# A change to a kernel

A Trainium2 kernel in Tile for eight cores. Each change is traced through the code before it is run; then its result is given, and at the end why.

## The inputs

From the reference program:

~~~python
D_MODEL = 2048
BATCH = 1
SEQ = 1024
DEPTH = 1
D_MIX = D_MODEL
POOL_WIDTH = D_MIX // 2
SSM_WIDTH = D_MIX - POOL_WIDTH
POOL_WINDOWS = (2, 4, 8, 16)
N_POOL_GROUPS = len(POOL_WINDOWS)
POOL_GROUP = POOL_WIDTH // N_POOL_GROUPS
SSM_GROUP = 16
N_SSM_GROUPS = SSM_WIDTH // SSM_GROUP
SSM_STATE = 64
PLE_DIM = 256
EPS = 1e-6
DT_MIN = 1e-3
DT_MAX = 1e-1
A_RE_MAX = -1e-4
kernel_name = "hybrid_pool_s5_parallel_heads"
_drawn_inputs = setup_float32
def setup_float32(seed: int = 0) -> dict:
    key = jax.random.key(0)
    ks = jax.random.split(key, 20)
    f32 = jnp.float32
    n = lambda k, shape, s: jax.random.normal(k, shape, f32) * s
    x = jax.random.normal(ks[0], (BATCH, SEQ, D_MODEL), f32)
    p = jax.random.normal(ks[1], (DEPTH, BATCH, SEQ, PLE_DIM), f32)
    norm_gain = 1.0 + n(ks[2], (DEPTH, D_MODEL), 0.02)
    w_in = n(ks[3], (DEPTH, D_MODEL, 2 * D_MIX), D_MODEL ** -0.5)
    w_pool = n(ks[4], (DEPTH, N_POOL_GROUPS, POOL_GROUP, POOL_GROUP), POOL_GROUP ** -0.5)
    pool_scale = 1.0 + n(ks[5], (DEPTH, POOL_WIDTH), 0.02)
    a_re = -0.5 + n(ks[6], (DEPTH, N_SSM_GROUPS, SSM_STATE), 0.01)
    a_im = (math.pi * jnp.arange(SSM_STATE, dtype=f32))[None, None, :] + n(
        ks[7], (DEPTH, N_SSM_GROUPS, SSM_STATE), 0.01)
    log_dt = jax.random.uniform(ks[8], (DEPTH, N_SSM_GROUPS), f32,
                                math.log(DT_MIN), math.log(DT_MAX))
    b_scale = (2.0 * SSM_GROUP) ** -0.5
    b_re = n(ks[9], (DEPTH, N_SSM_GROUPS, SSM_STATE, SSM_GROUP), b_scale)
    b_im = n(ks[10], (DEPTH, N_SSM_GROUPS, SSM_STATE, SSM_GROUP), b_scale)
    c_scale = SSM_STATE ** -0.5
    c_re = n(ks[11], (DEPTH, N_SSM_GROUPS, SSM_GROUP, SSM_STATE), c_scale)
    c_im = n(ks[12], (DEPTH, N_SSM_GROUPS, SSM_GROUP, SSM_STATE), c_scale)
    d_skip = n(ks[13], (DEPTH, SSM_WIDTH), 1.0)
    w_glu = n(ks[14], (DEPTH, SSM_WIDTH, 2 * SSM_WIDTH), SSM_WIDTH ** -0.5)
    w_out = n(ks[15], (DEPTH, D_MIX, D_MODEL), D_MIX ** -0.5)
    w_ple = n(ks[16], (DEPTH, PLE_DIM, D_MODEL), PLE_DIM ** -0.5)
    w_ple_gate = n(ks[17], (DEPTH, D_MODEL, D_MODEL), D_MODEL ** -0.5)
    final_gain = 1.0 + n(ks[18], (D_MODEL,), 0.02)
    return {"x": x, "p": p, "norm_gain": norm_gain, "w_in": w_in, "w_pool": w_pool,
            "pool_scale": pool_scale, "a_re": a_re, "a_im": a_im, "log_dt": log_dt,
            "b_re": b_re, "b_im": b_im, "c_re": c_re, "c_im": c_im, "d_skip": d_skip,
            "w_glu": w_glu, "w_out": w_out, "w_ple": w_ple, "w_ple_gate": w_ple_gate,
            "final_gain": final_gain}
def setup_float32(seed=0):
    import zlib
    import numpy as np
    out = dict(_drawn_inputs(seed))
    spreads = {}
    factors = {'norm_gain': 5.666,
     'pool_scale': 22.026,
     'a_re': 64.0,
     'a_im': 41.92,
     'log_dt': 42.184,
     'b_re': 58.896,
     'b_im': 58.88,
     'c_re': 59.28,
     'c_im': 58.264,
     'final_gain': 8.054,
     'p': 7.946,
     'w_ple': 7.938,
     'w_ple_gate': 8.0}
    for name, (base, spread) in spreads.items():
        noise = np.random.default_rng([zlib.crc32(name.encode()), seed]).standard_normal(out[name].shape)
        drawn = base * np.exp(spread * noise) if base else spread * noise
        out[name] = __import__('jax').numpy.asarray(drawn.astype(out[name].dtype))
    for name, factor in factors.items():
        out[name] = (out[name] * factor).astype(out[name].dtype)
    return out
def setup_inputs():
    return {k: jnp.asarray(v).astype(jnp.bfloat16) for k, v in setup_float32(0).items()}
~~~

## The kernel

This version passes the check below.

~~~python
import math
import numpy as np
from concourse import mybir, bass
from concourse.masks import make_identity
from concourse.libnrt import CoreAddress, get_dma_mask_from_physical, logical_to_physical_core_id
BF = mybir.dt.bfloat16
F32 = mybir.dt.float32
ACT = mybir.ActivationFunctionType
OP = mybir.AluOpType
RG = [list(range(8))]
ALL8 = ("core_a", "core_b", "hbm")
P = 128
MAGIC = 12582912.0
TWO_PI = 2.0 * math.pi
def input_shard_spec():
    return {
        "x": (None, ALL8, None),
        "p": (None, None, ALL8, None),
        "w_pool": (None, ("core_a", "core_b"), None, "hbm"),
        "pool_scale": (None, ALL8),
        "a_re": (None, ALL8, None),
        "a_im": (None, ALL8, None),
        "log_dt": (None, ALL8),
        "b_re": (None, ALL8, None, None),
        "b_im": (None, ALL8, None, None),
        "c_re": (None, ALL8, None, None),
        "c_im": (None, ALL8, None, None),
        "d_skip": (None, ALL8),
        "w_out": (None, None, ALL8),
        "w_ple": (None, None, ALL8),
        "w_ple_gate": (None, None, ALL8),
        "final_gain": (ALL8,),
    }
KEEP = {"w_ssm", "w_sg", "w_pg", "w_gl", "w_pe", "w_g", "w_p", "E1", "E2", "WV", "WS", "TB", "cosR", "sinR", "dec",
        "fg", "tab", "psc_raw", "ident", "mhalf", "F1", "Rk", "dk", "id16", "wpl", "p_sb", "us", "ut", "U", "zb", "zc", "xT0", "xT1", "sgs"}
def _core_table():
    t = np.zeros((8, 32), np.float32)
    for r in range(8):
        w = 2 << (r // 2)
        t[r, 0] = 1.0 / w
        for i in range(16):
            t[r, 1 + i] = w / min(i + 1, w)
    return t
def _split(v):
    c1 = np.float32(np.frombuffer(np.uint32(np.float32(v).view(np.uint32) & 0xFFFF0000).tobytes(), np.float32)[0])
    r = v - float(c1)
    c2 = np.float32(np.frombuffer(np.uint32(np.float32(r).view(np.uint32) & 0xFFFF0000).tobytes(), np.float32)[0])
    c3 = np.float32(r - float(c2))
    return float(c1), float(c2), float(c3)
def kernel(tc, ins, outs):
    nc = tc.nc
    out = outs[0]
    V, S, G, T, D = nc.vector, nc.scalar, nc.gpsimd, nc.tensor, nc.sync
    from contextlib import ExitStack
    with ExitStack() as es, ExitStack() as es2, ExitStack() as es3:
        pool = es.enter_context(tc.tile_pool(name="sb", bufs=1))
        ps = es.enter_context(tc.tile_pool(name="ps", bufs=1, space=bass.MemoryType.PSUM))
        cur = [pool]
        def sb(shape, dt, name, **kw):
            return (cur[0] if name not in KEEP else pool).tile(shape, dt, name=name, **kw)
        def acc(name):
            return ps.tile([P, 1024], F32, name=name, tag="acc", bufs=2)
        def sm(name, shape=None, dt=F32):
            return ps.tile(shape or [P, 512], dt, name=name, tag="sm", bufs=4)
        hn = [sb([P, 8, 512], BF, f"hn{q}") for q in range(4)]
        pT = sb([P, 2, 8, 128], BF, "pT")
        xc = sb([P, 8, 256], BF, "xc")
        gall = [sb([P, 8, 8, 128], BF, "gall")]
        yaall = [sb([P, 8, 512], BF, f"yaall{h}") for h in range(2)]
        yball = [sb([P, 8, 512], BF, f"yball{h}") for h in range(2)]
        u_ex = sb([P, 1024], BF, "u_ex")
        hall = hn
        fin = [yaall[0], yball[0], yaall[1], yball[1]]
        fsa = sb([P, 4, 9, 2], F32, "fsa")
        fsm = [fsa[:, q] for q in range(4)]
        shared = [*hn, pT, xc, *gall, *yaall, *yball, fsa, u_ex]
        early = ExitStack()
        cur[0] = early.enter_context(tc.tile_pool(name="early", bufs=1))
        es2.enter_context(tc.manual_schedule())
        V.memset(fsa[:], 1.0)
        V.memset(fsa[:, :, 8, :], 1e-6)
        SYNC = mybir.DependencyInfo(mybir.DependencyClass.Sync, mybir.DependencyReason.DATA)
        x_sb = sb([P, 2048], BF, "x_sb")
        for lo, hi in ((0, 1280), (1280, 2048)):
            D.dma_start(out=x_sb[:, lo:hi], in_=ins["x"][0, :, lo:hi])
        ident = sb([P, P], BF, "ident")
        make_identity(nc, ident[:])
        mhalf = sb([P, 1], F32, "mhalf")
        G.memset(mhalf[:], -0.5)
        cc = es3.enter_context(tc.collective(replica_groups=RG, shared_outs=[t[:] for t in shared], sems=25))
        sems = list(cc.sems)
        one = sb([P, 1], F32, "one")
        V.memset(one[:], 1.0)
        dummy = sb([P, 1], F32, "dummy")
        S.activation(dummy[:], one[:], ACT.Exp)
        pidS = D.partition_id()
        w_in = ins["w_in"]
        def wslice(pid, blk, n, lo=0, nk=16):
            return w_in[0, lo * P:(lo + nk) * P, bass.ds(pid * 128 + blk * 1024, n)].rearrange("(k p) c -> p k c", p=P)
        ldt = sb([P, 8], BF, "ldt")
        S.dma_start(out=ldt[:], in_=ins["log_dt"][0, :].partition_broadcast(P))
        a_raw = sb([8, 2, 2, 64], BF, "a_raw")
        for i, nm in enumerate(("a_re", "a_im")):
            S.dma_start(out=a_raw[:, i, :, :], in_=ins[nm][0, :, :].unsqueeze(1).to_broadcast([8, 2, 64]))
        gn_raw = sb([16, 128], BF, "gn_raw")
        S.dma_start(out=gn_raw[:], in_=ins["norm_gain"][0, :].rearrange("(k p) -> k p", p=P))
        w_ssm = sb([P, 16, 128], BF, "w_ssm", tag="wB")
        w_sg = sb([P, 16, 128], BF, "w_sg")
        def wload(w, blk, lo, n, after=None):
            ld = D.dma_start(out=w[:, lo:lo + n], in_=wslice(pidS, blk, 128, lo=lo, nk=n))
            if after is not None:
                tc.add_manual_dep(ld.ins, after.ins.name, SYNC)
        wload(w_ssm, 2, 0, 8)
        wload(w_sg, 3, 0, 8)
        c_raw = sb([P, 2, 2, 64], BF, "c_raw")
        b_raw = sb([P, 2, 8, 16], BF, "b_raw")
        for i, nm in enumerate(("c_re", "c_im")):
            D.dma_start(out=c_raw[:, i, :, :], in_=ins[nm][0, :, :, :].rearrange("g c n -> (g c) n").unsqueeze(1).to_broadcast([P, 2, 64]))
        for i, nm in enumerate(("b_re", "b_im")):
            for h in range(2):
                D.dma_start(out=b_raw[h * 64:(h + 1) * 64, i, :, :], in_=ins[nm][0, :, :, :].rearrange("g n c -> n g c"))
        dsk = sb([16, 8], BF, "dsk")
        D.dma_start(out=dsk[:], in_=ins["d_skip"][0, :].rearrange("(g c) -> c g", c=16))
        id16 = sb([16, 16], F32, "id16")
        TB = sb([P, 8, 128], BF, "TB")
        def bcast(dst, src, sem, pat="R p f -> S p R f", a2a=False, wait=True, **kw):
            k = {"rearrange": pat} if a2a else {"repeat": pat}
            return cc.remote_dma_broadcast_einops(dst, src, remote_sem=sem, **k, **kw)
        ss = sb([P, 5], F32, "ss")
        V.memset(ss[:, 4:5], 1e-6)
        junk = sb([P, 640], BF, "junk", tag="ta")
        junk2 = sb([P, 640], BF, "junk2", tag="tb")
        dt = sb([P, 8], F32, "dt")
        r2048 = 1.0 / math.sqrt(2048.0)
        for i, lo, n in ((0, 0, 640), (2, 1280, 384)):
            S.activation(junk[:, 0:n], x_sb[:, lo:lo + n], ACT.Square, scale=r2048, accum_out=ss[:, i:i + 1])
            half = x_sb[:, lo + n:lo + 2 * n]
            V.scalar_tensor_tensor(junk2[:, 0:n], half, 1.0 / 2048, half, OP.mult, OP.mult, accum_out=ss[:, i + 1:i + 2])
        S.activation(dt[:], ldt[:], ACT.Exp)
        aps = sm("aps", [P, 2, 8], BF)
        for i in range(2):
            T.transpose(aps[:, i, :], a_raw[:, i, :, :].rearrange("g h n -> g (h n)"), ident[:8, :8])
        a_s = acc("a_s")
        def warm(n):
            for _ in range(n):
                T.matmul(a_s[:, 0:512], lhsT=ident[:], rhs=x_sb[:, 0:512], start=True, stop=True)
        ms = sb([P, 1], F32, "ms")
        V.reduce_sum(ms[:], ss[:], axis=mybir.AxisListType.X)
        rstd = sb([P, 1], F32, "rstd")
        G.tensor_tensor(rstd[:], ms[:], mhalf[:], OP.pow)
        tau = sb([P, 4, 8, 9], F32, "tau")
        G.iota(tau[:], [[0, 4], [0, 8], [1, 9]], base=0, channel_multiplier=0, allow_small_or_imprecise_dtypes=True)
        kio = sb([P, 8, 128], F32, "kio", tag="tc")
        G.iota(kio[:], [[0, 8], [1, 128]], base=0, channel_multiplier=0, allow_small_or_imprecise_dtypes=True)
        lam_re = sb([P, 8], F32, "lam_re")
        lam_im = sb([P, 8], F32, "lam_im")
        V.tensor_scalar(lam_re[:], aps[:, 0, :], -1e-4, None, OP.min)
        V.tensor_copy(lam_im[:], aps[:, 1, :])
        Ad = sb([P, 8], F32, "Ad")
        ang = sb([P, 8], F32, "ang")
        V.tensor_mul(Ad[:], lam_re[:], dt[:])
        V.tensor_mul(ang[:], lam_im[:], dt[:])
        nrd = sb([P, 8], F32, "nrd")
        red = sb([P, 8], F32, "red")
        frac = sb([P, 8], F32, "frac")
        f8 = sb([P, 8], F32, "f8")
        n8 = sb([P, 8], F32, "n8")
        c1, c2, c3 = _split(TWO_PI)
        xn = sb([P, 2048], BF, "xn")
        gain = sb([P, 16], F32, "gain")
        gps = sm("gps", [P, 16], BF)
        T.transpose(gps[:], gn_raw[:], ident[:16, :16])
        xt = []
        ht = [sb([P, 512], BF, f"ht{q}") for q in range(4)]
        def trans(q):
            V.tensor_scalar(xn[:, q * 512:(q + 1) * 512], x_sb[:, q * 512:(q + 1) * 512], rstd[:, 0:1], None, OP.mult)
            if q == 0:
                V.tensor_copy(gain[:], gps[:])
            w = 2 if q == 0 else 4
            tp = [sm(f"xt{q}{c}", [P, w, 128], BF) for c in range(4 // w)]
            for i in range(4):
                kt = q * 4 + i
                T.transpose(tp[i // w][:, i % w, :], xn[:, kt * 128:(kt + 1) * 128], ident[:])
            xt.append(tp)
        def evac(q, lo=0, n=4):
            if q % 2 == 0:
                return V.tensor_mul(ht[q][:, lo * 128:(lo + n) * 128].rearrange("p (i t) -> p i t", i=n), xt[q][lo // n][:],
                                    gain[:, q * 4 + lo:q * 4 + lo + n].unsqueeze(2).to_broadcast([P, n, 128]))
            for i in range(4):
                r = S.activation(ht[q][:, i * 128:(i + 1) * 128], xt[q][0][:, i, :], ACT.Copy, scale=gain[:, q * 4 + i:q * 4 + i + 1])
            return r
        def send(q, sem=None, sl=slice(0, 512)):
            sem = sems[q] if sem is None else sem
            inc = bcast(hn[q][:, :, sl], ht[q][:, sl], sem)
            cc.wait_inc(sem, inc, acquire=[hn[q][:, :, sl]])
        warm(3)
        trans(0)
        trans(1)
        warm(2)
        evac(0, 0, 2)
        send(0, sems[21], slice(0, 256))
        ev0 = evac(0, 2, 2)
        send(0, sems[0], slice(256, 512))
        trans(2)
        trans(3)
        ev1 = evac(1)
        V.tensor_scalar(nrd[:], ang[:], 1.0 / TWO_PI, MAGIC, OP.mult, OP.add)
        V.tensor_scalar(nrd[:], nrd[:], MAGIC, None, OP.subtract)
        V.scalar_tensor_tensor(red[:], nrd[:], -c1, ang[:], OP.mult, OP.add)
        V.scalar_tensor_tensor(red[:], nrd[:], -c2, red[:], OP.mult, OP.add)
        V.scalar_tensor_tensor(red[:], nrd[:], -c3, red[:], OP.mult, OP.add)
        V.tensor_scalar(frac[:], red[:], 1.0 / TWO_PI, None, OP.mult)
        mg_in = sb([P, 8, 9], F32, "mg_in")
        V.tensor_mul(mg_in[:], tau[:, 0, :, :], Ad[:].unsqueeze(2).to_broadcast([P, 8, 9]))
        V.tensor_scalar(f8[:], frac[:], 8.0, None, OP.mult)
        V.tensor_scalar(n8[:], f8[:], MAGIC, MAGIC, OP.add, OP.subtract)
        V.tensor_sub(f8[:], f8[:], n8[:])
        mag = sb([P, 8, 9], F32, "mag")
        S.activation(mag[:], mg_in[:], ACT.Exp)
        S.activation(dummy[:], mag[:, 0, 0:1], ACT.Silu)
        send(1, sems[1], slice(0, 256))
        send(1, sems[23], slice(256, 512))
        ev2 = evac(2)
        send(2, sems[2], slice(0, 256))
        send(2, sems[24], slice(256, 512))
        ev3 = evac(3)
        G.tensor_mul(kio[:], kio[:], f8[:].unsqueeze(2).to_broadcast([P, 8, 128]))
        send(3, sems[3], slice(0, 256))
        send(3, sems[20], slice(256, 512))
        inc = bcast(xc[:], x_sb[:], sems[5], "R p (S c) -> S p R c", a2a=True)
        cc.wait_inc(sems[5], inc, acquire=[xc[:]])
        kr = sb([P, 8, 128], F32, "kr", tag="td")
        cps = sm("cps", [P, 2, 128], BF)
        for i in range(2):
            T.transpose(cps[:, i, :], c_raw[:, i].rearrange("p h n -> p (h n)"), ident[:])
        cT = sb([P, 2, 8, 16], F32, "cT")
        wload(w_ssm, 2, 8, 4, ev0)
        wload(w_sg, 3, 8, 4, ev1)
        wload(w_ssm, 2, 12, 4, ev2)
        wload(w_sg, 3, 12, 4, ev3)
        def proj(dst, w, q, tiles=range(4)):
            for h in range(2):
                for i in tiles:
                    kt = q * 4 + i
                    m = T.matmul(dst[:, h * 512:(h + 1) * 512], lhsT=w[:, kt, :],
                                 rhs=hn[q][:, 4 * h:4 * h + 4, i * 128:(i + 1) * 128],
                                 start=(kt == 0), stop=(kt == 15))
            return m
        a_g = acc("a_g")
        ph = sb([P, 4], F32, "ph")
        for i, (lo, hi) in enumerate(((0.25, 0.5), (0.5, 0.75), (0.25, 0.0), (0.5, 0.25))):
            V.memset(ph[0:64, i:i + 1], lo)
            V.memset(ph[64:128, i:i + 1], hi)
        th1 = sb([P, 2, 8], F32, "th1")
        th2 = sb([P, 2, 8], F32, "th2")
        V.tensor_scalar(th1[:, 0], frac[:], 0.25, None, OP.add)
        V.tensor_copy(th1[:, 1], frac[:])
        V.tensor_scalar(th2[:], th1[:], MAGIC, MAGIC, OP.add, OP.subtract)
        V.tensor_sub(th1[:], th1[:], th2[:])
        sc = sb([P, 2, 8], F32, "sc")
        S.activation(sc[:], th1[:], ACT.Sin, scale=6.283185)
        tt = sb([P, 4, 8, 9], F32, "tt")
        t2 = sb([P, 4, 8, 9], F32, "t2")
        V.tensor_mul(tt[:], tau[:], frac[:].unsqueeze(1).unsqueeze(3).to_broadcast([P, 4, 8, 9]))
        V.tensor_add(tt[:], tt[:], ph[:].unsqueeze(2).unsqueeze(3).to_broadcast([P, 4, 8, 9]))
        V.tensor_scalar(t2[:], tt[:], MAGIC, MAGIC, OP.add, OP.subtract)
        V.tensor_sub(tt[:], tt[:], t2[:])
        cs4 = sb([P, 4, 8, 9], F32, "cs4")
        S.activation(cs4[:], tt[:], ACT.Sin, scale=6.283185)
        nre = sb([P, 8], F32, "nre")
        nim = sb([P, 8], F32, "nim")
        den = sb([P, 8], F32, "den")
        tq = sb([P, 8], F32, "tq")
        tr = sb([P, 8], F32, "tr")
        qre = sb([P, 8], F32, "qre")
        qim = sb([P, 8], F32, "qim")
        V.tensor_mul(den[:], lam_re[:], lam_re[:])
        V.tensor_mul(tq[:], lam_im[:], lam_im[:])
        V.tensor_mul(nre[:], sc[:, 0], mag[:, :, 1])
        V.tensor_mul(nim[:], sc[:, 1], mag[:, :, 1])
        V.tensor_add(den[:], den[:], tq[:])
        V.tensor_scalar(nre[:], nre[:], 1.0, None, OP.subtract)
        V.reciprocal(den[:], den[:])
        V.tensor_mul(qre[:], nre[:], lam_re[:])
        V.tensor_mul(tq[:], nim[:], lam_im[:])
        V.tensor_mul(qim[:], nim[:], lam_re[:])
        V.tensor_mul(tr[:], nre[:], lam_im[:])
        V.tensor_add(qre[:], qre[:], tq[:])
        V.tensor_sub(qim[:], qim[:], tr[:])
        V.tensor_mul(qre[:], qre[:], den[:])
        V.tensor_mul(qim[:], qim[:], den[:])
        V.tensor_mul(cs4[:], cs4[:], mag[:].unsqueeze(1).to_broadcast([P, 4, 8, 9]))
        Y1 = sb([P, 8, 8], F32, "Y1")
        Y2 = sb([P, 8, 8], F32, "Y2")
        ty = sb([P, 8, 8], F32, "ty")
        tz = sb([P, 8, 8], F32, "tz")
        qreb = qre[:].unsqueeze(2).to_broadcast([P, 8, 8])
        qimb = qim[:].unsqueeze(2).to_broadcast([P, 8, 8])
        V.tensor_mul(Y1[:], cs4[:, 2, :, 0:8], qreb)
        V.tensor_mul(ty[:], cs4[:, 3, :, 0:8], qimb)
        V.tensor_mul(Y2[:], cs4[:, 3, :, 0:8], qreb)
        V.tensor_mul(tz[:], cs4[:, 2, :, 0:8], qimb)
        V.tensor_add(Y1[:], Y1[:], ty[:])
        V.tensor_sub(Y2[:], Y2[:], tz[:])
        F1 = sb([P, 8, 8, 16], BF, "F1")
        f1a = sb([P, 8, 8, 16], F32, "f1a", tag="ta")
        f1b = sb([P, 8, 8, 16], F32, "f1b", tag="tb")
        for j in range(8):
            V.tensor_mul(f1a[:, :, j, :], b_raw[:, 0], Y1[:, :, 7 - j:8 - j].to_broadcast([P, 8, 16]))
            (V if j < 3 else G).tensor_mul(f1b[:, :, j, :], b_raw[:, 1], Y2[:, :, 7 - j:8 - j].to_broadcast([P, 8, 16]))
        V.tensor_scalar(kr[:], kio[:], MAGIC, MAGIC, OP.add, OP.subtract)
        V.tensor_sub(kio[:], kio[:], kr[:])
        V.tensor_copy(cT[:].rearrange("p i g c -> p i (g c)"), cps[:])
        V.tensor_add(F1[:], f1a[:], f1b[:])
        S.activation(one[:], one[:], ACT.Copy)
        sinR = sb([P, 1024], BF, "sinR")
        cosR = sb([P, 1024], BF, "cosR")
        S.activation(sinR[:], kio[:].rearrange("p g k -> p (g k)"), ACT.Sin, scale=6.283185)
        hpi = sb([P, 1], F32, "hpi")
        V.memset(hpi[:], math.pi / 2)
        S.activation(kr[:], kio[:], ACT.Abs)
        S.activation(cosR[:], kr[:].rearrange("p g k -> p (g k)"), ACT.Sin, scale=-6.283185, bias=hpi[:])
        dec = sb([P, 8, 128], F32, "dec")
        V.tensor_copy(dec[:], mag[:, :, 8:9].to_broadcast([P, 8, 128]))
        V.memset(dec[:, :, 0:1], 0.0)
        warm(1)
        for q in range(3):
            for i in ((0, 1), (2, 3)):
                proj(a_s, w_ssm, q, i)
                m = proj(a_g, w_sg, q, i)
            if q == 1:
                w_p = sb([P, 16, 128], BF, "w_p")
                wload(w_p, 0, 0, 16, m)
                wpl = sb([P, 2, 128], BF, "wpl")
                odd = nc.s_assert_within(pidS & 1, 0, 1)
                for i in range(2):
                    D.dma_start(out=wpl[:, i, :], in_=ins["w_pool"][0, 0, bass.ds(odd * 128 if i == 0 else 128 - odd * 128, 128), :])
                w_pg = sb([P, 16, 128], BF, "w_pg")
                wload(w_pg, 1, 0, 16)
                p_sb = sb([P, 256], BF, "p_sb")
                D.dma_start(out=p_sb[:], in_=ins["p"][0, 0, :, :])
                psc_raw = sb([P, 1], BF, "psc_raw")
                D.dma_start(out=psc_raw[:], in_=ins["pool_scale"][0, :].rearrange("(p o) -> p o", o=1))
                fg = sb([P, 256], BF, "fg")
                D.dma_start(out=fg[:], in_=ins["final_gain"][:].partition_broadcast(P))
        proj(a_s, w_ssm, 3, (0, 1))
        proj(a_g, w_sg, 3, (0, 1))
        proj(a_s, w_ssm, 3, (2, 3))
        w_gl = sb([P, 8, 2, 128], BF, "w_gl", tag="wB")
        for i in range(2):
            D.dma_start(out=w_gl[:, :, i, :], in_=ins["w_glu"][0, :, bass.ds(pidS * 128 + i * 1024, 128)].rearrange("(k p) c -> p k c", p=P))
        w_pe = sb([P, 2, 256], BF, "w_pe")
        D.dma_start(out=w_pe[:], in_=ins["w_ple"][0, :, :].rearrange("(k p) c -> p k c", p=P))
        us = sb([P, 1024], BF, "us", tag="zb")
        S.copy(us[:, 0:512], a_s[:, 0:512])
        S.copy(us[:, 512:1024], a_s[:, 512:1024])
        WV = sb([P, 8, 128], BF, "WV")
        WS = sb([P, 8, 128], BF, "WS")
        wvp = sm("wvp", [P, 8, 128], BF)
        for g in range(8):
            T.transpose(wvp[:, g, :], F1[:, g].rearrange("p j c -> p (j c)"), ident[:])
        S.activation(WV[:], wvp[:], ACT.Copy)
        S.activation(WS[:, :, 0:64], wvp[:, :, 64:128], ACT.Copy)
        S.activation(WS[:, :, 64:128], wvp[:, :, 0:64], ACT.Copy, scale=-1.0)
        proj(a_g, w_sg, 3, (2, 3))
        tk = sm("tk", [P, 8, 128], BF)
        ut = sb([P, 8, 8, 16], BF, "ut", tag="zc")
        for j in range(8):
            T.transpose(tk[:, j, :], us[:, bass.ds(j, 128, 8)], ident[:])
        E1 = sb([P, 8, 9, 16], BF, "E1")
        E2 = sb([P, 8, 9, 16], BF, "E2")
        e1 = sb([P, 8, 9, 16], F32, "e1", tag="ta")
        e2 = sb([P, 8, 9, 16], F32, "e2", tag="tb")
        cre = cT[:, 0].unsqueeze(2).to_broadcast([P, 8, 9, 16])
        cim = cT[:, 1].unsqueeze(2).to_broadcast([P, 8, 9, 16])
        X1 = cs4[:, 0].unsqueeze(3).to_broadcast([P, 8, 9, 16])
        X2 = cs4[:, 1].unsqueeze(3).to_broadcast([P, 8, 9, 16])
        V.tensor_mul(e1[:], cre, X1)
        G.tensor_mul(e2[:], cim, X2)
        e3 = sb([P, 8, 9, 16], F32, "e3", tag="te")
        e4 = sb([P, 8, 9, 16], F32, "e4", tag="tf")
        G.tensor_mul(e4[:], cim, X1)
        V.tensor_add(E1[:], e1[:], e2[:])
        V.tensor_copy(ut[:].rearrange("p g j c -> p j g c"), tk[:].rearrange("p j (g c) -> p j g c", g=8))
        xT = [sb([P, 1024], BF, f"xT{ct}") for ct in range(2)]
        def x_trans(ct):
            xp = sm("xp", [P, 8, 128], BF)
            for R in range(8):
                T.transpose(xp[:, R, :], xc[:, R, ct * 128:(ct + 1) * 128], ident[:])
            S.copy(xT[ct][:].rearrange("p (j k) -> p k j", j=8), xp[:].rearrange("p r (k j) -> p (r k) j", j=8))
        x_trans(0)
        V.tensor_mul(e3[:], cre, X2)
        make_identity(nc, id16[:])
        dkf = sb([16, 8], F32, "dkf")
        dk = sb([16, 8, 16], F32, "dk")
        G.tensor_copy(dkf[:], dsk[:])
        G.tensor_mul(dk[:], id16[:].unsqueeze(1).to_broadcast([16, 8, 16]), dkf[:].unsqueeze(2).to_broadcast([16, 8, 16]))
        up = sm("up", [P, 8, 128], BF)
        for g in range(8):
            T.transpose(up[:, g, :], ut[:, g].rearrange("p j c -> p (j c)"), ident[:])
        U = sb([P, 8, 128], BF, "U")
        V.tensor_copy(U[:], up[:])
        Rk = sb([16, 8, 128], BF, "Rk")
        for hf in range(2):
            kp = sm("kp", [16, 4, 128])
            for g4 in range(4):
                g = hf * 4 + g4
                T.matmul(kp[:, g4, :], lhsT=F1[:, g, 7, :], rhs=E1[:, g, 0:8, :].rearrange("p t c -> p (t c)"), start=True, stop=True)
            gs = slice(hf * 4, hf * 4 + 4)
            V.tensor_add(Rk[:, gs, 0:16], kp[:, :, 0:16], dk[:, gs, :])
            S.copy(Rk[:, gs, 16:128], kp[:, :, 16:128])
        sgs = sb([P, 1024], BF, "sgs")
        for h in range(2):
            S.activation(sgs[:].rearrange("p (j k) -> p k j", j=8)[:, 64 * h:64 * h + 64, :],
                         a_g[:, h * 512:(h + 1) * 512].rearrange("p (k j) -> p k j", j=8), ACT.Silu)
        a_p = acc("a_p")
        proj(a_p, w_p, 0)
        V.tensor_sub(E2[:], e3[:], e4[:])
        G.memset(TB[:], 0.0)
        pidG = G.partition_id()
        tab_d = nc.inline_tensor(_core_table(), name="core_tab")
        tab = sb([P, 32], F32, "tab")
        G.dma_start(out=tab[:], in_=tab_d[bass.ds(pidG, 1), :].squeeze(0).partition_broadcast(P))
        early.close()
        cur[0] = es2.enter_context(tc.tile_pool(name="late", bufs=1, reuse_waits="tile"))
        zb = sb([P, 1024], BF, "zb", tag="zb")
        zc = sb([P, 8, 128], BF, "zc", tag="zc")
        zs = sb([P, 8, 128], BF, "zs")
        m1 = sb([P, 1024], F32, "m1", tag="m1")
        m2 = sb([P, 1040], F32, "m2", tag="m2")
        for h in range(2):
            vp = sm("vp")
            vs = sm("vs")
            for g4 in range(4):
                g = h * 4 + g4
                T.matmul(vp[:, g4 * 128:(g4 + 1) * 128], lhsT=WV[:, g, :], rhs=U[:, g, :], start=True, stop=True)
                T.matmul(vs[:, g4 * 128:(g4 + 1) * 128], lhsT=WS[:, g, :], rhs=U[:, g, :], start=True, stop=True)
            sl = slice(h * 512, (h + 1) * 512)
            V.tensor_mul(m1[:, sl], vp[:], cosR[:, sl])
            V.tensor_mul(m2[:, sl], vs[:], sinR[:, sl])
            V.tensor_add(m1[:, sl], m1[:, sl], m2[:, sl])
            V.tensor_tensor_scan(zb[:, sl], dec[:, 4 * h:4 * h + 4, :].rearrange("p g k -> p (g k)"), m1[:, sl], 0.0, OP.mult, OP.add)
            V.tensor_mul(zc[:, 4 * h:4 * h + 4].rearrange("p g k -> p (g k)"), zb[:, sl], cosR[:, sl])
            (G if h == 0 else V).tensor_mul(zs[:, 4 * h:4 * h + 4].rearrange("p g k -> p (g k)"), zb[:, sl], sinR[:, sl])
        proj(a_p, w_p, 1)
        x_trans(1)
        cs = sb([P, 16 + 1024], F32, "cs", tag="m2")
        ones = sb([P, 1024], BF, "ones")
        G.memset(ones[:], 1.0)
        G.memset(cs[:, 0:16], 0.0)
        proj(a_p, w_p, 2)
        proj(a_p, w_p, 3)
        u_me = sb([P, 1024], BF, "u_me")
        for h in range(2):
            S.copy(u_me[:, h * 512:(h + 1) * 512], a_p[:, h * 512:(h + 1) * 512])
        for arm in tc.SwitchCoreId([mybir.EngineType.Pool], n=128):
            rank = arm.logical % 8
            me = logical_to_physical_core_id(arm.logical, 0)
            mate = logical_to_physical_core_id(arm.logical - rank + (rank ^ 1), 0)
            to = CoreAddress.from_physical(mate)
            cc.remote_dma(u_ex[:], u_me[:], remote_sem=sems[22], pid=to.pnc, routing_id=to.rid, dma_engine_mask=get_dma_mask_from_physical(me, mate))
            cc.wait_inc(sems[22], bin(get_dma_mask_from_physical(mate, me)).count("1"), acquire=[u_ex[:]])
        pp = sm("pp", [P, 2, 128], BF)
        for i in range(2):
            T.transpose(pp[:, i, :], p_sb[:, i * 128:(i + 1) * 128], ident[:])
        pt_s = sb([P, 256], BF, "pt_s")
        S.copy(pt_s[:], pp[:].rearrange("p a b -> p (a b)"))
        inc = bcast(pT[:], pt_s[:].rearrange("p (a t) -> p a t", a=2), sems[4], "R p a t -> S p a R t")
        cc.wait_inc(sems[4], inc, acquire=[pT[:]])
        a_q = acc("a_q")
        proj(a_q, w_pg, 0)
        proj(a_q, w_pg, 1)
        w_g = sb([P, 16, 256], BF, "w_g", tag="wA")
        D.dma_start(out=w_g[:], in_=ins["w_ple_gate"][0, :, :].rearrange("(k p) c -> p k c", p=P))
        for j in range(8):
            D.dma_start(out=TB[j * 16:(j + 1) * 16, :, j * 16:128], in_=Rk[:, :, 0:(8 - j) * 16])
        w_o = sb([P, 16, 256], BF, "w_o", tag="wC")
        D.dma_start(out=w_o[:], in_=ins["w_out"][0, :, :].rearrange("(k p) c -> p k c", p=P))
        tot = []
        def ssm_out(h):
            yp = sm("yp")
            for g4 in range(4):
                g = h * 4 + g4
                b0 = g4 * 128
                T.matmul(yp[:, b0:b0 + 128], lhsT=TB[:, g, :], rhs=U[:, g, :], start=True, stop=False)
                T.matmul(yp[:, b0 + 1:b0 + 128], lhsT=E1[:, g, 1:9, :].rearrange("p t c -> p (t c)"), rhs=zc[:, g, 0:127], start=False, stop=False)
                T.matmul(yp[:, b0 + 1:b0 + 128], lhsT=E2[:, g, 1:9, :].rearrange("p t c -> p (t c)"), rhs=zs[:, g, 0:127], start=False, stop=True)
            for g4 in range(4):
                g = h * 4 + g4
                gl = sb([P, 128], BF, f"gl{g}")
                S.activation(gl[:], yp[:, g4 * 128:g4 * 128 + 128], ACT.Gelu_apprx_tanh)
                tot.append(bcast(gall[0][g * 16:(g + 1) * 16], gl[:].rearrange_multi_partition("(j c) k -> j c k", c=16), sems[6], "R j c k -> S c j R k"))
        ssm_out(0)
        ssm_out(1)
        cc.wait_inc(sems[6], sum(tot), acquire=[t[:] for t in gall])
        a_m = acc("a_m")
        for c, u in enumerate((u_me, u_ex)):
            for h in range(2):
                T.matmul(a_m[:, h * 512:(h + 1) * 512], lhsT=wpl[:, c, :], rhs=u[:, h * 512:(h + 1) * 512], start=(c == 0), stop=(c == 1))
        psc = sb([P, 1], F32, "psc")
        V.tensor_copy(psc[:], psc_raw[:])
        V.tensor_tensor_scan(cs[:, 16:], ones[:], a_m[:], 0.0, OP.mult, OP.add)
        pidV = V.partition_id()
        win = sb([P, 1024], F32, "win", tag="m1")
        V.tensor_sub(win[:], cs[:, 16:], cs[:, bass.ds(nc.s_assert_within(16 - (1 << ((pidV >> 1) + 1)), 0, 14), 1024)])
        V.tensor_mul(win[:, 0:16], win[:, 0:16], tab[:, 1:17])
        V.scalar_tensor_tensor(win[:], win[:], tab[:, 0:1], a_m[:], OP.mult, OP.subtract)
        proj(a_q, w_pg, 2)
        proj(a_q, w_pg, 3)
        pgs = sb([P, 1024], BF, "pgs")
        for h in range(2):
            S.activation(pgs[:, h * 512:(h + 1) * 512], a_q[:, h * 512:(h + 1) * 512], ACT.Silu)
        ya = sb([P, 1024], BF, "ya")
        V.scalar_tensor_tensor(ya[:].rearrange("p (j k) -> p k j", j=8), win[:].rearrange("p (k j) -> p k j", j=8), psc[:, 0:1],
                               pgs[:].rearrange("p (k j) -> p k j", j=8), OP.mult, OP.mult)
        inc = sum(bcast(yaall[h][:], ya[:, h * 512:(h + 1) * 512], sems[7]) for h in range(2))
        cc.wait_inc(sems[7], inc, acquire=[t[:] for t in yaall])
        ple = sb([P, 8, 256], BF, "ple")
        for b in range(0, 8, 2):
            pp_ = sm("plep", [P, 2, 256])
            for i in range(2):
                for k2 in range(2):
                    T.matmul(pp_[:, i, :], lhsT=pT[:, k2].rearrange("p r t -> p (r t)")[:, bass.ds(b + i, 128, 8)], rhs=w_pe[:, k2, :], start=(k2 == 0), stop=(k2 == 1))
            S.activation(ple[:, b:b + 2, :], pp_[:], ACT.Copy, scale=0.5)
        th = sb([P, 1024], F32, "th", tag="m1")
        tg = sb([P, 1040], F32, "tg", tag="m2")
        for h in range(2):
            ag = acc(f"ag{h}")
            for ct in (1, 0):
                for R in range(8):
                    T.matmul(ag[:, ct * 512:ct * 512 + 512], lhsT=w_gl[:, R, ct, :], rhs=gall[0][:, 4 * h:4 * h + 4, R, :],
                             start=(R == 0), stop=(R == 7))
            sl = slice(h * 512, (h + 1) * 512)
            S.activation(th[:, sl], ag[:, 512:1024], ACT.Tanh, scale=0.5)
            V.scalar_tensor_tensor(tg[:, sl], th[:, sl], 1.0, ag[:, 0:512], OP.add, OP.mult)
            yb = sb([P, 512], BF, f"yb{h}")
            V.scalar_tensor_tensor(yb[:], tg[:, sl], 0.5, sgs[:, sl], OP.mult, OP.mult)
            inc = bcast(yball[h][:], yb[:], sems[8 + h])
            cc.wait_inc(sems[8 + h], inc, acquire=[yball[h][:]])
        hnat = sb([P, 8, 256], BF, "hnat")
        hTs = [sb([P, 2, 512], BF, f"hT{h}") for h in range(2)]
        def natural(h, hT):
            hp = sm("hp", [P, 4, 256], BF)
            for b in range(4):
                for ct in range(2):
                    T.transpose(hp[:, b, ct * 128:(ct + 1) * 128], hT[:, ct, b * 128:(b + 1) * 128], ident[:])
            V.tensor_copy(hnat[:, 4 * h:4 * h + 4, :], hp[:])
        for h in range(2):
            hT = hTs[h]
            for ct in range(2):
                o_ = sm(f"ao{h}{ct}")[:]
                for R in range(8):
                    T.matmul(o_, lhsT=w_o[:, R, ct * 128:(ct + 1) * 128], rhs=yaall[h][:, R, :], start=(R == 0), stop=False)
                if h == 1 and ct == 0:
                    natural(0, hTs[0])
                for R in range(8):
                    T.matmul(o_, lhsT=w_o[:, 8 + R, ct * 128:(ct + 1) * 128], rhs=yball[h][:, R, :], start=False, stop=(R == 7))
                V.tensor_add(hT[:, ct, :], o_, xT[ct][:, h * 512:(h + 1) * 512])
            inc = sum(bcast(hall[2 * h + ct][:], hT[:, ct, :], sems[10 + h]) for ct in range(2))
            cc.wait_inc(sems[10 + h], inc, acquire=[hall[2 * h + ct][:] for ct in range(2)])
        pieces = [(b, 1) for b in range(8)]
        def gate(p):
            b0, n = pieces[p]
            fs = sb([P, n, 256], BF, f"fs{p}")
            sqs = sb([P, n], F32, f"sqs{p}")
            gp = sm("gp", [P, 2, 256])
            for i in range(n):
                b = b0 + i
                for R in range(8):
                    for ct in range(2):
                        T.matmul(gp[:, i, :], lhsT=hall[2 * (b // 4) + ct][:, R, (b % 4) * 128:(b % 4 + 1) * 128], rhs=w_g[:, R * 2 + ct, :],
                                 start=(R == 0 and ct == 0), stop=(R == 7 and ct == 1))
            if p == 7:
                v = fin[2][:, 0:1, 256:512]
                G.tensor_scalar(v, v, sts[5][:, 0:1], None, OP.mult)
            t_ = cur[0].tile([P, 1, 256], F32, name="t_", bufs=4)
            S.activation(t_[:, 0:n], gp[:, 0:n], ACT.Tanh, scale=0.5)
            if p == 7:
                finish(5, True)
            V.scalar_tensor_tensor(t_[:, 0:n], t_[:, 0:n], 1.0, ple[:, b0:b0 + n, :], OP.add, OP.mult)
            V.tensor_add(t_[:, 0:n], t_[:, 0:n], hnat[:, b0:b0 + n, :])
            (V if p >= 4 else G).tensor_mul(fs[:], t_[:, 0:n], fg[:].unsqueeze(1).to_broadcast([P, n, 256]))
            j_ = cur[0].tile([P, 256], BF, name="j_", bufs=2)
            for i in range(n):
                S.activation(j_[:], t_[:, i], ACT.Square, scale=r2048, accum_out=sqs[:, i:i + 1])
            q, o = b0 // 2, b0 % 2
            if p == 7:
                finish(5, True, slice(5, 6))
            for arm in tc.SwitchCoreId([mybir.EngineType.Pool], n=128):
                rank = arm.logical % 8
                root = logical_to_physical_core_id(arm.logical - rank, 0)
                to = CoreAddress.from_physical(root)
                masks = [get_dma_mask_from_physical(logical_to_physical_core_id(arm.logical - rank + r, 0), root) for r in range(8)]
                for dst, src in ((fin[q][:, rank, o * 256:(o + n) * 256], fs[:].rearrange("p a b -> p (a b)")), (fsm[q][:, rank, o:o + n], sqs[:])):
                    cc.remote_dma(dst, src, remote_sem=sems[12 + p], pid=to.pnc, routing_id=to.rid, dma_engine_mask=masks[rank])
                if rank == 0:
                    cc.wait_inc(sems[12 + p], 2 * sum(bin(m).count("1") for m in masks),
                                acquire=[fin[q][:, :, o * 256:(o + n) * 256], fsm[q][:, 0:8, o:o + n]])
        sts = {}
        def stats(p):
            b0, n = pieces[p]
            q, o = b0 // 2, b0 % 2
            sts[p] = st = sb([P, n], F32, f"st{p}")
            for i in range(n):
                V.reduce_sum(st[:, i:i + 1], fsm[q][:, :, o + i], axis=mybir.AxisListType.X)
            G.tensor_tensor(st[:], st[:], mhalf[:].to_broadcast([P, n]), OP.pow)
        def finish(p, act, part=None):
            q, o = p // 2, p % 2
            n = 2 if p >= 5 else 0
            v = fin[q][:, :, o * 256:(o + 1) * 256]
            if act:
                r = part or slice(8 - n, 8)
                S.activation(v[:, r], v[:, r], ACT.Copy, scale=sts[p][:, 0:1])
            else:
                for r in ((slice(0, 4), slice(4, 6)) if p == 7 else (slice(1, 5),) if p == 5 else (slice(0, 8 - n),)):
                    V.tensor_scalar(v[:, r], v[:, r], sts[p][:, 0:1], None, OP.mult)
        for p in range(8):
            gate(p)
            if p == 0:
                natural(1, hTs[1])
            if p >= 1:
                stats(p - 1)
            if p >= 2:
                finish(p - 2, False)
        for p in (6, 7):
            if p == 7:
                stats(7)
            finish(p, True)
            finish(p, False)
        for arm in tc.SwitchCoreId([mybir.EngineType.SP], n=128):
            if arm.logical % 8 == 0:
                for b in range(8):
                    for r in (slice(0, 4), slice(4, 8)) if b == 7 else (slice(0, 8),):
                        D.dma_start(out=out[0, bass.ds(b, 128, 8), :].rearrange("k (r c) -> k r c", r=8)[:, r], in_=fin[b // 2][:, r, (b % 2) * 256:(b % 2 + 1) * 256])
~~~

## The check

Each version is built for the chip and then run in the instruction-level simulator with its race detector on. The run must end, and the outputs must be finite and agree with the reference within bounds. A version can fail by a data race, a semaphore race, a deadlock, NaN or inf, wrong values, a read of memory that it has not written, or a refusal by the build. The simulator fills memory that was never written with NaN and refuses most reads of bytes that still belong to an earlier tile. Tile gives a tile its slot at its first write; tiles of one tag take their slots in the order in which the code first writes them, while other ready work may be reordered; a deadlock over slots is found when the kernel is built. The race detector takes semaphore waits and drains, with what follows from them, as order. Queue order serves between TensorE's matmuls and transposes, except in the row-tile case below; on another engine it does not order a compute instruction's write after an earlier compute instruction's read, whatever the distance. It also counts as data races, when nothing orders them, two engines on one PSUM bank and 32-partition quadrant, reads included; two matmuls from different row tiles of one tiling mode into one bank and quadrant; and two Pool instructions in which different Q7 cores both read or both write the same 16 partitions, the cores being counted from each operand's start partition. A wait on an engine's compute instruction covers its earlier compute instructions. Most reads of SBUF or PSUM bytes last written under another tensor's name are refused, padding included.

## Change 1, to the kernel above

~~~diff
--- before.py
+++ after.py
@@ -55,6 +55,7 @@
     with ExitStack() as es, ExitStack() as es2, ExitStack() as es3:
         pool = es.enter_context(tc.tile_pool(name="sb", bufs=1))
         ps = es.enter_context(tc.tile_pool(name="ps", bufs=1, space=bass.MemoryType.PSUM))
+        dpool = es.enter_context(tc.tile_pool(name="dr", bufs=1, space=bass.MemoryType.DRAM))
         cur = [pool]
         def sb(shape, dt, name, **kw):
             return (cur[0] if name not in KEEP else pool).tile(shape, dt, name=name, **kw)
@@ -330,30 +331,37 @@
                 m = proj(a_g, w_sg, q, i)
             if q == 1:
                 w_p = sb([P, 16, 128], BF, "w_p")
-                wload(w_p, 0, 0, 16, m)
+                for c in range(0, 16, 4):
+                    wload(w_p, 0, c, 4, m)
                 wpl = sb([P, 2, 128], BF, "wpl")
                 odd = nc.s_assert_within(pidS & 1, 0, 1)
                 for i in range(2):
                     D.dma_start(out=wpl[:, i, :], in_=ins["w_pool"][0, 0, bass.ds(odd * 128 if i == 0 else 128 - odd * 128, 128), :])
-                w_pg = sb([P, 16, 128], BF, "w_pg")
-                wload(w_pg, 1, 0, 16)
-                p_sb = sb([P, 256], BF, "p_sb")
-                D.dma_start(out=p_sb[:], in_=ins["p"][0, 0, :, :])
-                psc_raw = sb([P, 1], BF, "psc_raw")
-                D.dma_start(out=psc_raw[:], in_=ins["pool_scale"][0, :].rearrange("(p o) -> p o", o=1))
-                fg = sb([P, 256], BF, "fg")
-                D.dma_start(out=fg[:], in_=ins["final_gain"][:].partition_broadcast(P))
         proj(a_s, w_ssm, 3, (0, 1))
         proj(a_g, w_sg, 3, (0, 1))
         proj(a_s, w_ssm, 3, (2, 3))
+        us = sb([P, 1024], BF, "us", tag="zb")
+        for h in range(2):
+            S.copy(us[:].rearrange("p (j k) -> p k j", j=8)[:, 64 * h:64 * h + 64, :],
+                   a_s[:, h * 512:(h + 1) * 512].rearrange("p (k j) -> p k j", j=8))
+        U = sb([P, 8, 128], BF, "U")
+        ud = dpool.tile([P, 8, 128], BF, name="ud")
+        D.dma_start(out=ud[:].rearrange("p j k -> p (j k)"), in_=us[:])
+        for j in range(8):
+            D.dma_start(out=U[j * 16:(j + 1) * 16, :, :], in_=ud[:, j, :].rearrange("(g c) k -> c g k", c=16))
+        w_pg = sb([P, 16, 128], BF, "w_pg")
+        wload(w_pg, 1, 0, 16)
+        p_sb = sb([P, 256], BF, "p_sb")
+        D.dma_start(out=p_sb[:], in_=ins["p"][0, 0, :, :])
+        psc_raw = sb([P, 1], BF, "psc_raw")
+        D.dma_start(out=psc_raw[:], in_=ins["pool_scale"][0, :].rearrange("(p o) -> p o", o=1))
+        fg = sb([P, 256], BF, "fg")
+        D.dma_start(out=fg[:], in_=ins["final_gain"][:].partition_broadcast(P))
         w_gl = sb([P, 8, 2, 128], BF, "w_gl", tag="wB")
         for i in range(2):
             D.dma_start(out=w_gl[:, :, i, :], in_=ins["w_glu"][0, :, bass.ds(pidS * 128 + i * 1024, 128)].rearrange("(k p) c -> p k c", p=P))
         w_pe = sb([P, 2, 256], BF, "w_pe")
         D.dma_start(out=w_pe[:], in_=ins["w_ple"][0, :, :].rearrange("(k p) c -> p k c", p=P))
-        us = sb([P, 1024], BF, "us", tag="zb")
-        S.copy(us[:, 0:512], a_s[:, 0:512])
-        S.copy(us[:, 512:1024], a_s[:, 512:1024])
         WV = sb([P, 8, 128], BF, "WV")
         WS = sb([P, 8, 128], BF, "WS")
         wvp = sm("wvp", [P, 8, 128], BF)
@@ -363,10 +371,6 @@
         S.activation(WS[:, :, 0:64], wvp[:, :, 64:128], ACT.Copy)
         S.activation(WS[:, :, 64:128], wvp[:, :, 0:64], ACT.Copy, scale=-1.0)
         proj(a_g, w_sg, 3, (2, 3))
-        tk = sm("tk", [P, 8, 128], BF)
-        ut = sb([P, 8, 8, 16], BF, "ut", tag="zc")
-        for j in range(8):
-            T.transpose(tk[:, j, :], us[:, bass.ds(j, 128, 8)], ident[:])
         E1 = sb([P, 8, 9, 16], BF, "E1")
         E2 = sb([P, 8, 9, 16], BF, "E2")
         e1 = sb([P, 8, 9, 16], F32, "e1", tag="ta")
@@ -381,7 +385,6 @@
         e4 = sb([P, 8, 9, 16], F32, "e4", tag="tf")
         G.tensor_mul(e4[:], cim, X1)
         V.tensor_add(E1[:], e1[:], e2[:])
-        V.tensor_copy(ut[:].rearrange("p g j c -> p j g c"), tk[:].rearrange("p j (g c) -> p j g c", g=8))
         xT = [sb([P, 1024], BF, f"xT{ct}") for ct in range(2)]
         def x_trans(ct):
             xp = sm("xp", [P, 8, 128], BF)
@@ -395,11 +398,6 @@
         dk = sb([16, 8, 16], F32, "dk")
         G.tensor_copy(dkf[:], dsk[:])
         G.tensor_mul(dk[:], id16[:].unsqueeze(1).to_broadcast([16, 8, 16]), dkf[:].unsqueeze(2).to_broadcast([16, 8, 16]))
-        up = sm("up", [P, 8, 128], BF)
-        for g in range(8):
-            T.transpose(up[:, g, :], ut[:, g].rearrange("p j c -> p (j c)"), ident[:])
-        U = sb([P, 8, 128], BF, "U")
-        V.tensor_copy(U[:], up[:])
         Rk = sb([16, 8, 128], BF, "Rk")
         for hf in range(2):
             kp = sm("kp", [16, 4, 128])
@@ -428,6 +426,9 @@
         zs = sb([P, 8, 128], BF, "zs")
         m1 = sb([P, 1024], F32, "m1", tag="m1")
         m2 = sb([P, 1040], F32, "m2", tag="m2")
+        proj(a_p, w_p, 1)
+        x_trans(1)
+        proj(a_p, w_p, 2)
         for h in range(2):
             vp = sm("vp")
             vs = sm("vs")
@@ -442,14 +443,11 @@
             V.tensor_tensor_scan(zb[:, sl], dec[:, 4 * h:4 * h + 4, :].rearrange("p g k -> p (g k)"), m1[:, sl], 0.0, OP.mult, OP.add)
             V.tensor_mul(zc[:, 4 * h:4 * h + 4].rearrange("p g k -> p (g k)"), zb[:, sl], cosR[:, sl])
             (G if h == 0 else V).tensor_mul(zs[:, 4 * h:4 * h + 4].rearrange("p g k -> p (g k)"), zb[:, sl], sinR[:, sl])
-        proj(a_p, w_p, 1)
-        x_trans(1)
+        proj(a_p, w_p, 3)
         cs = sb([P, 16 + 1024], F32, "cs", tag="m2")
         ones = sb([P, 1024], BF, "ones")
         G.memset(ones[:], 1.0)
         G.memset(cs[:, 0:16], 0.0)
-        proj(a_p, w_p, 2)
-        proj(a_p, w_p, 3)
         u_me = sb([P, 1024], BF, "u_me")
         for h in range(2):
             S.copy(u_me[:, h * 512:(h + 1) * 512], a_p[:, h * 512:(h + 1) * 512])
~~~

### Trace

1. The diff, hunk by hunk.
 - A DRAM pool `dpool`, bufs=1, is added.
 - The `w_p` load is split into four loads of 4 k-tiles, each with a dep on `m`. The loads of `w_pg`, `p_sb`, `psc_raw`, `fg` move later.
 - `us` is written earlier, in (j k) order. `U` is filled through DRAM tile `ud`: one store, eight loads.
 - `tk`, `ut` (tag "zc") and their transposes and copy go; so do `up` and the old `U` copy. Two "sm" slots are requested less.
 - `proj(a_p, w_p, 1)`, `x_trans(1)`, `proj(a_p, w_p, 2)` move before the vp/vs loop; `proj(a_p, w_p, 3)` comes after it.

2. Split load. `for c in range(0, 16, 4): wload(w_p, 0, c, 4, m)` calls `wload(w, blk, lo, n, after)`, so blk=0, lo=c, n=4. For c=0 it writes `w_p[:, 0:4]` from rows 0..511; c=4 takes rows 512..1023; c=12 takes 1536..2047. The union is 16 k-tiles, disjoint. `m` is the last `proj(a_g, w_sg, 1, (2,3))` matmul, issued before. This closes on `w_in[0, lo * P:(lo + nk) * P, ...]`.

3. Layout of `us`. Old: `us[c, t]`, t = k*8+j, and `tk[:, j]` transposed `us[:, ds(j,128,8)]`, giving [k, c] for each j. Then `ut[k, g, j, c16] = tk[k, j, g*16+c16]`, and `U[(j c), g, k] = ut[k, g, j, c]`. So U[j*16+c, g, k] = u[g*16+c, 8k+j].
 New: `us` viewed as "p (j k) -> p k j", slice k = 64h..64h+63, from `a_s` columns h*512 + (k j). Thus us[p, j*128+64h+k'] = a_s[p, 512h+8k'+j]. With k = 64h+k', time is 8k+j. `ud[p, j, k]` gets that. The load takes `ud[:, j, :]` as [128, 128], "(g c) k -> c g k", c=16: [16, 8, 128]. Destination `U[j*16:(j+1)*16, :, :]` is [16, 8, 128]. U[j*16+c, g, k] = u[g*16+c, 8k+j]. Equal. First trip j=0 writes partitions 0..15; j=3 writes 48..63; j=7 writes 112..127.

4. Is time order in `a_s` as assumed? `rhs=hn[q][:, 4*h:4*h+4, ...]` has R outer and t inner, so columns run through time, as the old stride-8 slices also needed. `a_s` columns 0..511 (h=0) are one bank, 512..1023 another. The final matmul into `a_s` is `proj(a_s, w_ssm, 3, (2, 3))`, printed before the new copies, kt=15 with stop. No later write of `a_s` occurs in code: `warm` was before. The `acc` tag next asks for a slot with `a_p`, which waits on these ACT reads.

5. Legality of the ScalarE copies. Output AP partition plus 64 with step 1 and 8 with step 128; input 64 with step 8 and 8 contiguous... shapes [128, 64, 8] on both sides. The output is in SBUF, bf16, so the PSUM narrow-write rule is not touched. Element alignment holds.

6. DRAM round trip. Who writes `ud` before the reads? `D.dma_start(out=ud[:].rearrange("p j k -> p (j k)"), in_=us[:])`, whole tile, same name. Does anything order the eight loads after the store? The Trainium skill's DMA page states that two DMAs on one queue are not ordered and the second must wait on the first's completion semaphore. `ud` is a tile of a pool with `space=bass.MemoryType.DRAM`, so Tile tracks its accesses and emits the wait from the RAW dependency; loads of `ud[:, j, :]` overlap the stored region. `tc.manual_schedule()` is open, but the rest of the kernel relies on the same tracking: `TB` rows are loaded from `Rk` written by V and S with no explicit wait. The two explicit deps in `wload` only delay loads without a data dependency. So the wait on SP exists: closed by `ud` being a pool tile.

7. Does a `tile` of a DRAM pool accept [128, 8, 128] bf16? The pool form is documented. The pool is entered on `es`, as `pool` is; its exit is last. Its release falls after all uses. `ud[:]` rearranged "p j k -> p (j k)" is contiguous.

8. The DMA access patterns. Load source: c step 1024, g step 16*1024, k step 1: three dims, last contiguous 128 elements, 256 bytes. Destination: partition 16, then 8 and 128, contiguous 1024. The partition steps only in dim 0. Descriptors: 128 runs per load over 16 engines, far under 65,535. Both slowest dims are 16.

9. Queue blocking on SP. The store waits for ACT's `us`, and every later SP DMA follows, `w_pg`, `p_sb`, `psc_raw`, `fg`, `w_gl`, `w_pe` among them. Is there a cycle? `us` needs `a_s`, whose matmuls need `hn[3]` and `w_ssm` and stand behind matmuls that read `w_sg`; `w_ssm` and `w_sg` are loaded earlier on SP. The remote broadcasts issue from some engine not stated; their sends precede in code. `w_p` waits for `m` in q=1, which needs `w_sg[:, 4:8]` and `hn[1]`, earlier. The loads of q=3 use `w_ssm[:, 12:16]`, issued before `w_p`. No later SP item is needed for `us`. `us` itself has tag "zb", kept in `pool`.

10. Tags. `w_gl` uses "wB", sharing with `w_ssm`; its first write waits for `proj(a_s, w_ssm, 3, (2,3))`, code before. That still holds, and no `w_ssm` read follows. "zb": `us` first, then `zb`. But `zb` is written by `V.tensor_tensor_scan(zb...)` after `us` has been released: its last reader is now the store DMA. Fulfilled since U depends on it. `us`, `zb` are in KEEP so both use `pool`. "zc": `ut` vanishes; `zc` is alone in its tag. bufs=1, one tile, no wait. The size of both was 2048 bytes per partition, so space is unchanged; `U` and others were already in `pool`.

11. The name `U` is now created before `early.close()`; it is in KEEP, so `pool`. `w_pg` etc. also KEEP. First writes move order but each has its own tag. Space does not grow.

12. PSUM "sm" order, bufs=4. Sequence: ..., wvp, xp, kp, kp, then late: xp (x_trans(1)), vp, vs, vp, vs, pp. `xp` in x_trans(1) needs `xc` received, released by the S.copy to `xT[1]`. `wvp` is released by the three ACT activations. Requests take slots when earlier readers finish; no reader needs a later PE item: vp, vs are read by V's muls against `cosR`, `sinR`, earlier. No cycle.
 PE and ACT: ACT in code order does `us`, WV, WS, xT0, Rk, sgs, xT1, u_me. `sgs` needs `a_g`, `proj(a_g, w_sg, 3, (2,3))` earlier. `a_p = acc("a_p")` takes the slot of `a_s`; freed after the `us` copies. `a_q` takes `a_g`'s slot after `sgs`.

13. Accumulation of `a_p`. q=0 start at kt=0, q=1, q=2, then vp/vs groups, then q=3 with stop at kt=15. vp/vs sit in other banks of tag "sm". Each `a_p` half has its own bank, so `first_mm` of others does not clear it. The `u_me` copies follow q=3 in code.

14. Tag "m2": `cs` has its first write `G.memset(cs[:, 0:16], 0.0)`, after the last read of `m2` in the loop; order kept. `x_trans(1)` writes `xT1`, KEEP. `xT[1]` is defined before. In the `late` pool, `reuse_waits="tile"` covers the early bytes: `zs`, `m1`, `m2` first writes wait for early tiles. The removed `tk`/`ut` had no early tile. `us`, which a DMA reads, and `U`, which DMAs write, are KEEP. `F1`, `E1` KEEP.

15. U's readers: `T.matmul(vp..., rhs=U[:, g, :])` covers all 128 partitions, so it waits on eight DMAs. An instruction with many DMA waits: eight loads on one HWDGE path spread over up to eight DMA-HW processors; TB is already read by matmuls after eight loads on SP. The builder must split waits either way. The `Rk`-to-`TB` construct also proves partition-offset destinations at multiples of 16 for DMA. `ssm_out` also reads U, later.

16. Semaphores: no collective sem or count changes. `u_ex` remote send, `pT` broadcast stay in order. No Pool operand is altered; G.memset(ones) has the same neighbours except that its Pool predecessor is still the `zs` mul for h=0; as before.

17. Weighing. No fault followed from the steps. The riskiest access is the load of `ud[:, j, :]` after the SP store; it closes on `ud` being a tile of `dpool`, whose RAW dependency Tile turns into a semaphore wait. The residue is how a DRAM tile behaves under manual scheduling and whether the builder takes it. The forecast is a pass.

Verdict before the run: it passes the check (chance of passing: 82 in 100).

### Result

The version passed the check.

## Why change 1 passed

A near version deadlocked:

~~~text
concourse.bass_interp.DeadlockException: Deadlock detected!
Tile m2_570 (needed by I-612, InstTensorTensor from kernel.py::445) is waiting for a slot of tag 'm2' (without tag= or offset=, a tile's tag is its name) of pool 'late' (bufs=1); all of that tag's slots are held by cs_589.
If the tiles on a line above must be live at the same time, raise bufs= for their tag or give some of them another tag.
Core 0, ins I-613, InstTensorTensor from kernel.py::446 deadlocked waiting for instruction I-612, InstTensorTensor from kernel.py::445 to complete in instruction I-613
[cut]
~~~

From that version to this one:

~~~diff
--- before.py
+++ after.py
@@ -429,8 +429,4 @@
         proj(a_p, w_p, 1)
         x_trans(1)
-        cs = sb([P, 16 + 1024], F32, "cs", tag="m2")
-        ones = sb([P, 1024], BF, "ones")
-        G.memset(ones[:], 1.0)
-        G.memset(cs[:, 0:16], 0.0)
         proj(a_p, w_p, 2)
         for h in range(2):
@@ -449,4 +445,8 @@
             (G if h == 0 else V).tensor_mul(zs[:, 4 * h:4 * h + 4].rearrange("p g k -> p (g k)"), zb[:, sl], sinR[:, sl])
         proj(a_p, w_p, 3)
+        cs = sb([P, 16 + 1024], F32, "cs", tag="m2")
+        ones = sb([P, 1024], BF, "ones")
+        G.memset(ones[:], 1.0)
+        G.memset(cs[:, 0:16], 0.0)
         u_me = sb([P, 1024], BF, "u_me")
         for h in range(2):
~~~

The easiest place to break was the "m2" tag, which has one slot in pool `late` (bufs=1). `m2` is first written by `V.tensor_mul(m2[:, sl], vs[:], sinR[:, sl])` inside the vp/vs loop, and `cs` by `G.memset(cs[:, 0:16], 0.0)`. Tile hands out slots of a tag in the order of first writes in the code.

In the passing version the `cs` lines stand after the loop and after `proj(a_p, w_p, 3)`, so `m2` takes the slot, finishes with `V.tensor_add(m1[:, sl], m1[:, sl], m2[:, sl])` of h=1, and `cs` follows.

The near version moved `proj(a_p, w_p, 1)` and `proj(a_p, w_p, 2)` before the loop and carried the `cs` memset with them. There `cs` took the slot first. Its last reads, in the window subtraction, come after the scan into `cs[:, 16:]`, far past the loop, and `tc.manual_schedule()` keeps VectorE's instructions in code order, so `m2` could never get the slot: the message says `m2_570` waits and the slot is "held by cs_589".

The other risk, the loads of `ud[:, j, :]` after the store, is ordered because `ud` is a pool tile whose write-then-read Tile turns into a wait. The index map also agrees: U[j*16+c, g, k] = u[g*16+c, 8k+j] before and after.

The trace in hindsight. The forecast was right. Step 14 closed the deciding risk: `cs` is first written "after the last read of `m2` in the loop; order kept". Steps 3 and 6 closed the new data path.
Step 12's order of "sm" tiles is right, since `tk` and `up` are gone. Step 6 is false in one count: it speaks of "The two explicit deps in `wload`", but `wload` has one `tc.add_manual_dep` line, and eight loads pass `after` to it, four of them the `w_p` loads. The forecast did not rest on that count.
Step 6 leaned on the passing `TB` loads, and step 17 left open whether the builder takes a DRAM tile under `manual_schedule`; the pass settles both for the build and simulator, not for a chip.

To carry over. When projections are moved ahead of a loop, check that the first write of any tile sharing a bufs=1 tag with a tile of that loop does not move ahead with them, if its last read comes after the loop.
